# A change to a kernel

A Trainium2 kernel in raw Bass. Each change is traced through the code before it is run; then its result is given, and at the end why.

## The inputs

From the reference program:

~~~python
D_MODEL = 1024
BATCH = 1
SEQ = 512
DEPTH = 2
DEC_BATCH = 1
DEC_SEQ = 64
PAST_LEN = 256
CHUNK = 64
QBLK = 128
HEAD_DIM = 64
N_HEADS = D_MODEL // 128
BRANCH_W = N_HEADS * HEAD_DIM
N_BRANCH = 3
N_IDX = 4
IDX_DIM = 64
TOPK_MAX = 256
ROT_DIM = HEAD_DIM // 4
ROPE_THETA = 500000.0
D_FF = ((8 * D_MODEL // 3 + 255) // 256) * 256
CONV_W = 3
FORGET_BIAS = 2.0
EPS = 1e-6
NEG = -1e30
IN_SIZES = (BRANCH_W, HEAD_DIM, HEAD_DIM, N_IDX * IDX_DIM, IDX_DIM, N_IDX,
            BRANCH_W, BRANCH_W, BRANCH_W,
            BRANCH_W, BRANCH_W, BRANCH_W, N_HEADS)
IN_W = sum(IN_SIZES)
kernel_name = 'hybrid_stream_encoder_dsa_stickbreak_fox_step'
_drawn_inputs = setup_inputs
def setup_inputs(seed: int = 0) -> dict:
    key = jax.random.key(seed)
    ks = jax.random.split(key, 24)
    f32 = jnp.float32
    nrm = lambda k, shape, scale=1.0: scale * jax.random.normal(k, shape, f32)
    F2 = 2 * D_FF
    return {
        'x_prompt': nrm(ks[0], (BATCH, SEQ, D_MODEL)),
        'x_sample': nrm(ks[1], (DEC_BATCH, DEC_SEQ, D_MODEL)),
        'cache_a_k': nrm(ks[2], (DEPTH, DEC_BATCH, PAST_LEN, HEAD_DIM)),
        'cache_a_v': nrm(ks[3], (DEPTH, DEC_BATCH, PAST_LEN, HEAD_DIM)),
        'cache_a_idx_k': nrm(ks[4], (DEPTH, DEC_BATCH, PAST_LEN, IDX_DIM)),
        'cache_b_k': nrm(ks[5], (DEPTH, DEC_BATCH, PAST_LEN, N_HEADS, HEAD_DIM)),
        'cache_b_v': nrm(ks[6], (DEPTH, DEC_BATCH, PAST_LEN, N_HEADS, HEAD_DIM)),
        'cache_c_k': nrm(ks[7], (DEPTH, DEC_BATCH, PAST_LEN, N_HEADS, HEAD_DIM)),
        'cache_c_v': nrm(ks[8], (DEPTH, DEC_BATCH, PAST_LEN, N_HEADS, HEAD_DIM)),
        'cache_c_logf': jax.nn.log_sigmoid(FORGET_BIAS + nrm(ks[9], (DEPTH, DEC_BATCH, PAST_LEN, N_HEADS))),
        'state_ffn_conv': nrm(ks[10], (DEPTH, DEC_BATCH, CONV_W - 1, F2)),
        'norm_mix': 1.0 + nrm(ks[11], (DEPTH, D_MODEL), 0.02),
        'w_in': nrm(ks[12], (DEPTH, D_MODEL, IN_W), D_MODEL ** -0.5),
        'b_f': FORGET_BIAS + nrm(ks[13], (DEPTH, N_HEADS), 0.5),
        'w_branch': nrm(ks[14], (DEPTH, N_BRANCH, BRANCH_W, D_MODEL), BRANCH_W ** -0.5),
        'w_gate': nrm(ks[15], (DEPTH, D_MODEL, N_BRANCH * D_MODEL), D_MODEL ** -0.5),
        'w_out': nrm(ks[16], (DEPTH, D_MODEL, D_MODEL), D_MODEL ** -0.5),
        'norm_ffn': 1.0 + nrm(ks[17], (DEPTH, D_MODEL), 0.02),
        'w_up': nrm(ks[18], (DEPTH, D_MODEL, F2), D_MODEL ** -0.5),
        'conv_w': nrm(ks[19], (DEPTH, CONV_W, F2), CONV_W ** -0.5),
        'conv_b': nrm(ks[20], (DEPTH, F2), 0.02),
        'w_down': nrm(ks[21], (DEPTH, D_FF, D_MODEL), D_FF ** -0.5),
        'norm_final': 1.0 + nrm(ks[22], (D_MODEL,), 0.02),
    }
def setup_inputs(seed=0):
    import zlib
    import numpy as np
    out = dict(_drawn_inputs(seed))
    spreads = {}
    factors = {}
    for name, (base, spread) in spreads.items():
        noise = np.random.default_rng([zlib.crc32(name.encode()), seed]).standard_normal(out[name].shape)
        drawn = base * np.exp(spread * noise) if base else spread * noise
        out[name] = __import__('jax').numpy.asarray(drawn.astype(out[name].dtype))
    for name, factor in factors.items():
        out[name] = (out[name] * factor).astype(out[name].dtype)
    return out
~~~

## The kernel

This version passes the check below. Parts that the changes do not touch are left out, as marked.

~~~python
from contextlib import ExitStack
import concourse.bass as bass
from concourse import mybir
F32 = mybir.dt.float32
F32R = mybir.dt.float32r
BF16 = mybir.dt.bfloat16
ALU = mybir.AluOpType
ACT = mybir.ActivationFunctionType
AX_X = mybir.AxisListType.X
P = 128
D_MODEL = 1024
KD = D_MODEL // P
# ... lines 13 to 15 left out
T = TP + TS
HALF = T // 2
PAST = 256
KEYS = T + PAST
HD = 64
HEADS = 8
# ... lines 22 to 31 left out
ROT = 16
# ... lines 33 to 35 left out
B, C, A = 0, 1, 2
# ... lines 37 to 48 left out
RAW_SLOTS = 2
# ... lines 50 to 71 left out
PAIRS = HEADS // 2
# ... lines 73 to 75 left out
SP_Z, SP_S, SP_X = 1024, (1280, 1408, 1792), 1920
STAGE = ((0, 1024), (1024, 2048), (2048, 2560), (2560, 2944))
I_SEG = ((0, 512, 640), (1024, 384, 256), (1792, 256, 0))
# ... lines 79 to 84 left out
def encoder(nc, xT, w, const, masks, par, ki_past, v_past, bc_k_past, bc_v_past, lf_past,
            y, o_ki, o_k, o_v, o_av, o_lf, o_conv):
    with ExitStack() as ctx:
        def sb(name, shape, dt=F32):
            return ctx.enter_context(nc.sbuf_tensor(name, shape, dt))
        def shared(*groups):
            made, size = [], 0
            for group in groups:
                with ExitStack() as stage:
                    made += [stage.enter_context(nc.sbuf_tensor(n, s, d)) for n, s, d in group]
                words = 0
                for _, s, d in group:
                    n = 1
                    for m in s[1:]:
                        n *= m
                    words += n // 2 if d == BF16 else n
                size = max(size, words)
            sb(groups[0][0][0] + "_space", [P, size])
            return made
        x = sb("x", [P, KD, T])
        xh = sb("xh", [P, KD, T], F32R)
        xl = sb("xl", [P, KD, T], F32R)
        q, k, v, g, _, oh, _, ol, ah, al = shared(
            [("q", [P, 4, T], F32), ("k", [P, 4, KEYS], F32), ("v", [P, 7, HEADS * HD], F32),
             ("g", [P, KD, T], F32)],
# ... lines 110 to 124 stand in the diff
            [("before_xp", [P, 2944 + 2 * T], F32), ("xp", [P, KD, 2 * TS], F32R)])
        scores = sb("scores", [P, 1152])
        scores_s = sb("scores_s", [P, PAST + TS])
        top8 = sb("top8", [P, 4, 8])
        raw = [sb(f"raw{i}", [P, 1024]) for i in range(RAW_SLOTS)]
# ... lines 130 to 134 left out
        cf, _, tri = shared(
# ... lines 136 to 152 left out
        clf, one8, nf = zf[0:HEADS, 4 * T:4 * T + PAST], zf[0:HEADS, 2600:2600 + TP], zf[0:HEADS, 3136:3136 + KEYS]
        part16 = zf[0:HEADS, 4 * T:4 * T + KEYS // 2].bitcast(BF16)
        dbank = [ctx.enter_context(nc.psum_tensor(f"d{i}", [P, 1024], F32)) for i in range(2)]
        ab = ctx.enter_context(nc.psum_tensor("ab", [P, 4, 512], F32))
        dv = [d[:, 512 - HALF:512 + HALF] for d in dbank]
        dhalf = [[d[:, 512 - HALF:512], d[:, 512:512 + HALF]] for d in dbank]
        norm_out = [ab[:, 0, 512 - HALF:512], ab[:, 1, 0:HALF]]
        norm_both = ab[:].rearrange("p a b -> p (a b)")[:, 512 - HALF:512 + HALF]
        iq1_out = [ab[:, 2, 512 - HALF:512], ab[:, 3, 0:HALF]]
        iq1_both = ab[:].rearrange("p a b -> p (a b)")[:, 1536 - HALF:1536 + HALF]
        turned_small = ab[:, 0, 0:5 * TURNED]
        def sem(name):
            return ctx.enter_context(nc.semaphore(name))
# ... lines 166 to 172 stand in the diff
        dfree = [sem("dfree0"), sem("dfree1")]
        shifted, norms, acc_ready, lns, rstd_ready, iq1_taken, xh_ready = map(sem, (
            "shifted", "norms", "acc_ready", "lns", "rstd_ready", "iq1_taken", "xh_ready"))
        xl_ready = [sem("xl_even"), sem("xl_odd")]
        first_squares, last_square, last_sum = sem("first_squares"), sem("last_square"), sem("last_sum")
        first_half, last_x, samples_paired = sem("first_half"), sem("last_x"), sem("samples_paired")
        roped = sem("roped")
        past_i, past_b, past_c = sem("past_i"), sem("past_b"), sem("past_c")
        v_taken, v_ready, small_turned, small_taken = sem("v_taken"), sem("v_ready"), sem("small_turned"), sem("small_taken")
        logf_mm, ly_ready, lt_ready, logf_ready, fparts_ready = map(sem, (
            "logf_mm", "ly_ready", "lt_ready", "logf_ready", "fparts_ready"))
# ... lines 184 to 189 stand in the diff
        z_ready, gate_lns, gate_subs = sem("z_ready"), sem("gate_lns"), sem("gate_subs")
        hb_ready, taps, conv_done, silu_done, act_ready, ah_ready, al_ready = map(sem, (
            "hb_ready", "taps", "conv_done", "silu_done", "act_ready", "ah_ready", "al_ready"))
        st_ki, st_k, st_v, st_small, st_lf, st_conv, st_y = map(sem, (
            "st_ki", "st_k", "st_v", "st_small", "st_lf", "st_conv", "st_y"))
        layer_stored = sem("layer_stored")
        conv_rows, y_ready = sem("conv_rows"), sem("y_ready")
        dve_steps, act_steps, pool_steps = sem("dve_steps"), sem("act_steps"), sem("pool_steps")
# ... lines 198 to 217 left out
        ntri, none = tri[:, 0:P], tri[:, P:2 * P]
# ... lines 219 to 230 left out
        block = ctx.enter_context(nc.Block())
        @block.sync
        def _(sp):
# ... lines 234 to 244 stand in the diff
                sp.dma_start(raw[u % 2][:], w[u]).then_inc(landed[u % 2], 16)
                if u == 2:
                    sp.dma_start(w1[:, 0:M_END], masks).then_inc(s_masks, 16)
                if u == 3:
                    for a, rows in in_rows(const[:, C_COS:C_END]):
                        sp.dma_start(cf[a:a + 8, C_COS:C_END], rows).then_inc(s_angles, 16)
                if u == 7:
                    sp.dma_start(pr[:, R_CW:R_END], par[:, R_CW:R_END]).then_inc(s_taps, 16)
                if u % UNITS == 5:
                    l = u // UNITS
                    if l:
                        sp.wait_ge(idx_added, l * 8)
                    for a, rows in in_rows(ki_past[l:l + 1].rearrange("a p t n -> (a p) t n")):
                        sp.dma_start(k2[a:a + 8, :, T:KEYS], rows).then_inc(past_k2, 16)
                if u % UNITS == 9:
                    l = u // UNITS
                    sp.wait_ge(roped, l * 8 + 1)
# ... lines 262 to 272 stand in the diff
            n = [0]
            def square(j):
                if j == 0:
                    pool.tensor_tensor(sumsq[:], x[:, 0, :], x[:, 0, :], ALU.mult).then_inc(pool_steps, 1)
# ... lines 277 to 280 left out
                pool.tensor_tensor(sq[:], x[:, j, :], x[:, j, :], ALU.mult).then_inc(pool_steps, 1)
                n[0] += 1
                pool.wait_ge(pool_steps, n[0])
                pool.tensor_tensor(sumsq[:], sumsq[:], sq[:], ALU.add).then_inc(pool_steps, 1)
                n[0] += 1
            def low_z(l, kk):
                pool.wait_ge(xh_ready, (l * 3 + 1) * KD + kk + 1)
                pool.tensor_tensor(xl[:, kk, :], z[:, kk, :], xh[:, kk, :].bitcast(F32), ALU.subtract).then_inc(xl_ready[1], 1)
            for l in range(LAYERS):
# ... lines 290 to 294 left out
                for m in (B, C):
# ... lines 296 to 301 left out
                    pool.dma_start(ov[:, 0:TP, :].rearrange("a (t p) n -> (a p) t n", p=P), v[:, 0:4, :]).then_inc(st_v, 16)
                    pool.dma_start(ov[:, TP:T, :].rearrange("a p n -> (a p) n"), v[0:TS, 4, :]).then_inc(st_v, 16)
                    if m == B:
                        for p in range(PAIRS):
# ... lines 306 to 311 stand in the diff
                    wait_taken(pool, l, D_OUT + j)
                    square(j)
                pool.wait_ge(pool_steps, n[0])
                pool.sem_inc(acc_ready, 1)
                for f in range(2):
                    with pool.Fori(0, FH) as i:
                        pool.wait_ge(ah_ready, l * FT + f * FH + i + 1)
                        pool.tensor_tensor(al[:, bass.ds(i, 1), :].rearrange("p a n -> p (a n)"), at[:],
                                           ah[:, bass.ds(i, 1), :].rearrange("p a n -> p (a n)").bitcast(F32),
                                           ALU.subtract).then_inc(al_ready, 1)
# ... lines 322 to 337 left out
        def _(act):
            steps = [0]
            split = [0]
            def high_parts(l, upto, at_chunk=None):
                while split[0] <= upto:
                    c = split[0]
                    high_part(l * CHUNKS, l * (UNITS // 2), c)
# ... lines 345 to 353 stand in the diff
                if v_ + in_half in TURNED_UNITS:
                    act.activation(as_turned(wh[:, c % SPLIT_SLOTS, :], 0), as_stored(stored, 0), ACT.Copy)
                    act.activation(as_turned(wh[:, c % SPLIT_SLOTS, :], 1), as_stored(stored, 1), ACT.Copy).then_inc(high_done, 1)
                else:
                    act.activation(wh[:, c % SPLIT_SLOTS, :], stored, ACT.Copy).then_inc(high_done, 1)
            def shift(tile, half):
                for a in range(0, P, 32):
                    b = a + 32 if a % 64 == 0 else a - 32
                    ins = act.activation(half[a:a + 32, :], tile[b:b + 32, :], ACT.Copy)
                ins.then_inc(shifted, 1)
            def rsqrt_of(count, part=slice(0, T)):
                act.wait_ge(norms, count)
                act.activation(rstd[:, part], norm_both[:, part], ACT.Ln, bias=eps[:], scale=1.0 / D_MODEL).then_inc(lns, 1)
                act.wait_ge(lns, count)
                act.activation(rstd[:, part], rstd[:, part], ACT.Exp, scale=-0.5).then_inc(rstd_ready, 1)
            def round_x(kk, gain):
                act.activation(xh[:, kk, :], x[:, kk, :], ACT.Copy, scale=gain).then_inc(xh_ready, 1)
            def round_z(l, kk):
                act.wait_ge(z_ready, l * KD + kk + 1)
                act.activation(xh[:, kk, :], z[:, kk, :], ACT.Copy).then_inc(xh_ready, 1)
            def gate_ln(l, m, h):
                wait_taken(act, l, D_G[m] + 2 * h)
                part = tmp[:]
                act.activation(part, g[:, h, :], ACT.Abs).then_inc(act_steps, 1)
                steps[0] += 1
                act.wait_ge(act_steps, l * ACT_STRIDE + steps[0])
                act.activation(part, part, ACT.Exp, scale=-1.0).then_inc(act_steps, 1)
                steps[0] += 1
                act.wait_ge(act_steps, l * ACT_STRIDE + steps[0])
                act.activation(part, part, ACT.Ln, bias=1.0).then_inc(gate_lns, 1)
            def gate_exp(l, m, h):
                act.wait_ge(gate_subs, l * 24 + 8 * m + h + 1)
                act.activation(g[:, h, :], g[:, h, :], ACT.Exp).then_inc(gates_ready, 1)
            act.preload_act_table_set("natural_log_exp_and_others")
            act.wait_ge(s_par, 16)
# ... lines 389 to 396 stand in the diff
                act.activation(z[:, kk, :] if kk else sumsq[:], x[:, kk, :], ACT.Square).then_inc(first_squares, 1)
                if kk in (4, 5):
                    high_part(0, 0, kk)
            for l in range(LAYERS):
# ... lines 401 to 417 left out
                act.dma_start(k[:, :, T:KEYS], bc_k_past[2 * l:2 * l + 1].rearrange("a p t n -> (a p) t n")).then_inc(past_b, 16)
# ... lines 419 to 428 left out
                for m in (B, C, A):
                    if m == C:
                        act.wait_ge(chunks, chunks_done(l, 2 * U_BR[B] + KD))
                        act.dma_start(k[:, :, T:KEYS], bc_k_past[2 * l + 1:2 * l + 2].rearrange("a p t n -> (a p) t n")).then_inc(past_c, 16)
# ... lines 433 to 435 left out
                    if m == B:
                        for pair in range(2):
                            for s in range(4):
# ... lines 439 to 443 left out
                                if s < 3:
                                    a, n, _ = I_SEG[s]
# ... lines 446 to 448 left out
                                else:
                                    act.activation(w1[:, I_SAMPLES:I_SAMPLES + PAST + TS], ab[:, 2, 0:PAST + TS], ACT.Relu).then_inc(relus, 1)
# ... lines 451 to 462 left out
                    for p in range(PAIRS):
                        cg = 2 * U_G[m] + 4 * p
                        if m == B:
                            t3 = l * 3 * PAIRS + 3 * p
                            at_step = {}
                            def soft_abs(s):
                                act.wait_ge(zs, t3 + s + 1)
                                a, b = YZX[s]
                                act.activation(w1[:, a:b], slot_of(m, s), ACT.Abs).then_inc(act_steps, 1)
                                steps[0] += 1
                                at_step[s] = steps[0]
                            def soft_exp(s):
                                act.wait_ge(act_steps, here + at_step[s])
                                a, b = YZX[s]
                                act.activation(w1[:, a:b], w1[:, a:b], ACT.Exp, scale=-1.0).then_inc(act_steps, 1)
                                steps[0] += 1
                                at_step[s] = steps[0]
                            def soft_ln(s):
                                act.wait_ge(act_steps, here + at_step[s])
                                a, b = YZX[s]
                                act.activation(w1[:, a:b], w1[:, a:b], ACT.Ln, bias=1.0).then_inc(soft, 1)
                            def weigh(s):
                                act.wait_ge(sufs, t3 + s + 1)
                                if p:
                                    act.wait_ge(pvs, l * 3 * PAIRS + p)
                                a, b = YZX[s]
                                act.activation(w2[:, a:b], slot_of(m, s), ACT.Exp).then_inc(atts, 1)
                            if p:
                                high_parts(l, cg + 3)
                            for n_, step_ in enumerate((soft_abs, soft_exp, soft_ln)):
# ... lines 493 to 500 left out
                            soft_abs(2)
                            soft_exp(2)
                            soft_ln(2)
# ... lines 504 to 509 stand in the diff
                            gate_exp(l, m, 2 * p)
                            weigh(2)
                            high_parts(l, cg + 6)
                            continue
                        first_pair = m == C and p == 0
                        t4 = l * 8 * PAIRS + 4 * (PAIRS * (m - C if m == C else 1) + p)
# ... lines 516 to 538 left out
                        def turn_step(s):
                            act.wait_ge(turned, t4 + s + 1)
                            if s == 0:
                                act.wait_ge(pvs, l * 3 * PAIRS + PAIRS * m + p)
                            a, b = STAGE[s]
                            o = 512 if s == 3 else 0
                            act.activation(w2[:, a:b], dbank[1 - gate_bank(m)][:, o:o + b - a], ACT.Copy).then_inc(pts, 1)
# ... lines 546 to 598 left out
                def silu(f, i):
                    act.wait_ge(conv_done, START + 2 * (l * FT + f * FH + i) + 1)
                    act.activation(cv[:, 0, :], cv[:, 0, :], ACT.Silu).then_inc(silu_done, 1)
                def round_a(f, i):
                    act.wait_ge(act_ready, START + l * FT + f * FH + i + 1)
                    act.activation(ah[:, bass.ds(i, 1), :].rearrange("p a n -> p (a n)"), at[:], ACT.Copy).then_inc(ah_ready, 1)
# ... lines 605 to 611 left out
                if l == 0:
                    act.wait_ge(s_taps, 16)
# ... lines 614 to 634 left out
            def prescale(half, j):
                part = slice(HALF * half, HALF * half + HALF)
                act.activation(z[:, j, part], x[:, j, part], ACT.Copy, scale=pr[:, R_GE + j:R_GE + j + 1]).then_inc(prescaled, 1)
# ... lines 638 to 641 left out
            for half in range(2):
# ... lines 643 to 645 left out
                act.wait_ge(last_x, half + 1)
# ... lines 647 to 649 left out
        def _(dve):
# ... lines 651 to 656 left out
            def settle():
                dve.wait_ge(dve_steps, base[0] + steps[0])
            def low_part(before, c, in_half=0):
                dve.wait_ge(high_done, before + c + 1)
                stored = raw[(c // 2) % 2][:, (c % 2) * 512:(c % 2) * 512 + 512]
                highs, lows = wh[:, c % SPLIT_SLOTS, :].bitcast(F32), wl[:, c % SPLIT_SLOTS, :]
                if c // 2 + in_half in TURNED_UNITS:
                    dve.tensor_tensor(as_turned(lows, 0), as_stored(stored, 0), as_turned(highs, 0), ALU.subtract)
                    dve.tensor_tensor(as_turned(lows, 1), as_stored(stored, 1), as_turned(highs, 1), ALU.subtract).then_inc(low_done, 1)
                else:
                    dve.tensor_tensor(lows, stored, highs, ALU.subtract).then_inc(low_done, 1)
# ... lines 668 to 687 left out
            def rope(l, n, tile, half):
                dve.wait_ge(shifted, l * 7 + n + 1)
                step(dve.tensor_tensor(tile, tile, cf[:, C_COS:C_COS + T], ALU.mult))
                step(dve.tensor_tensor(half, half, cf[:, C_SIN:C_SIN + T], ALU.mult))
                settle()
                dve.tensor_tensor(tile, tile, half, ALU.add).then_inc(roped, 1)
            def plus(l, p, s):
                dve.wait_ge(soft, (l * PAIRS + p) * 3 + s + 1)
# ... lines 696 to 698 left out
            def sums_of(l, p):
                plus(l, p, 0)
                dve.tensor_copy(hi[:, 0:1024], w1[:, 0:1024]).then_inc(sp_his, 1)
# ... lines 702 to 704 left out
                dve.tensor_tensor(lo[:, 1024:1920], w1[:, 1024:1920], hi[:, 1024:1920].bitcast(F32), ALU.subtract).then_inc(sp_los, 1)
            def stage_of(l, m, p, s):
                return l * 8 * PAIRS + 4 * (PAIRS * (0 if m == C else 1) + p) + s + 1
            def max_step(l, m, p, s):
                dve.wait_ge(ss, stage_of(l, m, p, s))
                if s == 0:
                    last = dve.reduce_max(nm[:, 0:2], ab[:, 0:2, :], AX_X, negate=True)
                elif s == 1:
                    dve.reduce_max(nm[:, 2:4], ab[:, 2:4, 0:128], AX_X, negate=True)
                    last = dve.reduce_max(nm[:, 4:6], ab[:, 2:4, 128:512], AX_X, negate=True)
                elif s == 2:
                    last = dve.reduce_max(nm[:, 6:8], ab[:, 0:2, 0:256], AX_X, negate=True)
                else:
                    last = dve.reduce_max(nm[:, 8:9], ab[:, 2, 0:384], AX_X, negate=True)
                last.then_inc(maxes, 1)
            def scale_step(l, m, p, s):
                dve.wait_ge(exps, stage_of(l, m, p, s))
                c0, c1 = ((0, 2), (2, 6), (6, 8), (8, 9))[s]
                step(dve.reciprocal(ri[:, c0:c1], rs[:, c0:c1]))
                settle()
                for i in range(2):
                    a = STAGE[s][0]
                    if s == 0:
                        a += 512 * i
                        last = dve.tensor_scalar(w1[:, a:a + 512], w1[:, a:a + 512], ri[:, i:i + 1], None, ALU.mult)
                    elif s == 1:
                        a += 512 * i
                        dve.tensor_scalar(w1[:, a:a + 128], w1[:, a:a + 128], ri[:, 2 + i:3 + i], None, ALU.mult)
                        last = dve.tensor_scalar(w1[:, a + 128:a + 512], w1[:, a + 128:a + 512], ri[:, 4 + i:5 + i], None, ALU.mult)
                    elif s == 2:
                        a += 256 * i
                        last = dve.tensor_scalar(w1[:, a:a + 256], w1[:, a:a + 256], ri[:, 6 + i:7 + i], None, ALU.mult)
                    elif i == 0:
                        last = dve.tensor_scalar(w1[:, a:a + 384], w1[:, a:a + 384], ri[:, 8:9], None, ALU.mult)
                last.then_inc(scaled, 1)
            def split_high(p):
                dve.tensor_copy(oh[:, p, :], q[:, p, :]).then_inc(oh_ready, 1)
            def split_low(l, m, p):
                dve.wait_ge(oh_ready, l * 12 + 4 * m + p + 1)
                dve.tensor_tensor(ol[:, p, :], q[:, p, :], oh[:, p, :].bitcast(F32), ALU.subtract).then_inc(ol_ready, 1)
            def take_output(l, m, p):
                dve.wait_ge(pvs, l * 3 * PAIRS + PAIRS * m + p + 1)
                dve.tensor_copy(q[:, p, :], o_bank(m)).then_inc(o_ready, 1)
                return l * 3 * PAIRS + PAIRS * m + p + 1
# ... lines 749 to 751 left out
            def gate_sub(l, m, h):
                dve.wait_ge(gate_lns, l * 24 + 8 * m + h + 1)
                dve.scalar_tensor_tensor(g[:, h, :], g[:, h, :], 0.0, tmp[:], ALU.min, ALU.subtract).then_inc(gate_subs, 1)
            step(dve.memset(fparts[:], 0.0))
            step(dve.memset(eps[:], EPS))
            step(dve.memset(av[64:P, 4, :], 0.0))
            settle()
# ... lines 759 to 766 stand in the diff
                dve.wait_ge(first_squares, kk + 1)
                settle()
                step(dve.tensor_tensor(sumsq[:], sumsq[:], z[:, kk, :], ALU.add))
                if kk in (4, 5):
                    low_part(0, kk)
            settle()
            dve.sem_inc(acc_ready, 1)
            first = steps[0]
            def pair_samples():
                dve.tensor_copy(xp[:, :, 0:TS], xh[:, :, TP:T].bitcast(F32))
                dve.tensor_copy(xp[:, :, TS:2 * TS], xl[:, :, TP:T].bitcast(F32)).then_inc(samples_paired, 1)
            def constants():
# ... lines 779 to 783 left out
                dve.tensor_copy(cb[:], w1[:, 0:M_END]).then_inc(s_bf, 1)
            for l in range(LAYERS):
# ... lines 786 to 796 left out
                dve.scalar_tensor_tensor(iq[:, 1, :], iq1_both, 0.125, rstd[:], ALU.mult, ALU.mult).then_inc(iq1_taken, 1)
# ... lines 798 to 813 left out
                for r, row in enumerate(ROWS):
# ... lines 815 to 819 left out
                for s in range(2):
                    for r in range(2):
                        ins = dve.tensor_copy(k2[64 * r:64 * r + 64, s, 0:T], z[64 * s:64 * s + 64, 7, :])
                ins.then_inc(roped, 1)
                low_parts(l, 11)
                rope(l, 1, iq[:, 0, :], scores[:, 0:T])
# ... lines 826 to 836 stand in the diff
                step(dve.scalar_tensor_tensor(spf, ly, 0.0, lt, ALU.max, ALU.add))
                settle()
                dve.tensor_scalar(lfo, spf, -1.0, None, ALU.mult).then_inc(logf_ready, 1)
                take_query(l, B, 1)
                low_parts(l, 15)
                def forget_sums():
                    dve.wait_ge(past_i, 32 * (l + 1))
                    step(dve.tensor_tensor_scan(nf[:, 0:TP], one8, spf[:, 0:TP], 0.0, ALU.mult, ALU.add))
                    step(dve.tensor_tensor_scan(nf[:, T:KEYS], one8[:, 0:PAST], clf, 0.0, ALU.mult, ALU.subtract))
                    settle()
                    step(dve.tensor_tensor_scan(nf[:, TP:T], one8[:, 0:TS], spf[:, TP:T], nf[:, KEYS - 1:KEYS], ALU.mult, ALU.add))
                    settle()
# ... lines 849 to 857 left out
                def index_adds(pair, s):
                    dve.wait_ge(relus, l * 8 + 4 * pair + s + 1)
                    for i in range(2 if s < 3 else 1):
# ... lines 861 to 865 left out
                        if pair or i:
                            dve.wait_ge(idx_added, l * 14 + (7 * pair + I_ADDS[s] - 1 if i else I_ADDS[s]))
                            dve.scalar_tensor_tensor(dst, src, wt, dst, ALU.mult, ALU.add).then_inc(idx_added, 1)
                        else:
                            dve.tensor_scalar(dst, src, wt, None, ALU.mult).then_inc(idx_added, 1)
                for m in (B, C, A):
                    for j in range(2 if m == B else 0, 4):
# ... lines 873 to 884 left out
                        if m == C and j == 0:
                            pair_samples()
                        low_parts(l, 2 * U_Q[m] + 2 * j + 5)
                        if m == A and j:
                            rope(l, 2 + j, q[:, j - 1, :], scores[:, T * ((j - 1) % 2):T * ((j - 1) % 2) + T])
                        if m == A and j == 2:
                            max_step(l, m, 0, 0)
                    if m == B:
                        dve.wait_ge(idx_added, l * 14 + 14)
                        step(dve.tensor_copy(w1[0:TS, 0:PAST + TS], scores_s[TS:P, :]))
                        settle()
# ... lines 896 to 901 stand in the diff
                        step(dve.memset(chosen[0:TS, 1344:1408], NEG))
                        settle()
                    if m != A:
                        for n in range(7):
# ... lines 906 to 916 left out
                        dve.scalar_tensor_tensor(v[0:TS, 4, :], values[0:TS, 0:512], rt[0:TS, 5:6], v[0:TS, 4, :], ALU.mult, ALU.add).then_inc(dfree[D_V[m] % 2], 1)
# ... lines 918 to 952 left out
                    for p in range(PAIRS):
                        cg = 2 * U_G[m] + 4 * p
                        if m == B:
# ... lines 956 to 960 left out
                                sums_of(l, p)
                            if p:
                                gate_sub(l, m, 2 * p - 1)
                            gate_take(l, m, 2 * p)
# ... lines 965 to 971 stand in the diff
                            if p == PAIRS - 1:
                                dve.wait_ge(st_k, 16 * (2 * l + m + 1))
                                for o in range(p):
                                    split_high(o)
                            top_round(2 * p)
                            if p < PAIRS - 1:
# ... lines 978 to 980 left out
                        if p:
                            max_step(l, m, p, 0)
# ... lines 983 to 989 left out
                        if p or m == A:
                            scale_step(l, m, p, 1)
# ... lines 992 to 997 left out
                        if m == C:
                            top_round(8 + 2 * p)
                        low_parts(l, cg + 4)
# ... lines 1001 to 1010 stand in the diff
                                top_round(9 + 2 * p)
                            else:
                                dve.wait_ge(st_k, 16 * (2 * l + m + 1))
                                for o in range(p):
# ... lines 1015 to 1018 left out
                    o = take_output(l, m, PAIRS - 1)
                    dve.wait_ge(o_ready, o)
                    split_high(PAIRS - 1)
# ... lines 1022 to 1056 left out
                for j in range(KD):
# ... lines 1058 to 1063 left out
                    dve.tensor_tensor(x[:, j, :], x[:, j, :], dv[d % 2], ALU.add).then_inc(dfree[d % 2], 1)
# ... lines 1065 to 1072 left out
                dve.tensor_tensor(sumsq[:], sumsq[:], tmp[:], ALU.add).then_inc(last_sum, 1)
# ... lines 1074 to 1078 left out
                if l == 0:
                    dve.wait_ge(s_taps, 16)
                def ffn_low(f, i, c):
                    low_part(l * CHUNKS + f * (2 * U_HALF) + 4 * i, 2 * U_UP + 4 + c)
                def take_up(f, i, s):
# ... lines 1084 to 1088 left out
                    dve.tensor_tensor(hb[:, s, 516:580], hv[:, 512:576], rstd[:, 512:576], ALU.mult).then_inc(hb_ready, 1)
# ... lines 1090 to 1092 left out
                def convolve(f, i, s):
# ... lines 1094 to 1096 left out
                    dve.scalar_tensor_tensor(cv[:, s, :], hb[:, s, 1:T + 3], pr[:, bass.ds(R_CW + CONV * row + 1, 1)],
                                             cv[:, s, :], ALU.mult, ALU.add).then_inc(dve_steps, 1)
                    dve.wait_ge(dve_steps, now + 1)
                    dve.scalar_tensor_tensor(cv[:, s, :], hb[:, s, 0:T + 2], pr[:, bass.ds(R_CW + CONV * row, 1)],
                                             cv[:, s, :], ALU.mult, ALU.add).then_inc(conv_done, 1)
                for f in range(2):
                    with dve.Fori(0, FH) as i:
# ... lines 1104 to 1116 left out
                        dve.tensor_tensor(at[:, TP:T], cv[:, 0, TP + 2:T + 2], cv[:, 1, TP + 2:T + 2], ALU.mult).then_inc(act_ready, 1)
                    last = f and l == LAYERS - 1
                    for j in range(KD - last):
# ... lines 1120 to 1128 left out
                        dve.tensor_tensor(x[:, j, :], x[:, j, :], dv[d % 2], ALU.add).then_inc(dfree[d % 2], 1)
# ... lines 1130 to 1136 left out
            def end_half(half):
                part = slice(HALF * half, HALF * half + HALF)
                dve.tensor_tensor(x[:, KD - 1, part], x[:, KD - 1, part], dv[(D_DOWN + KD - 1) % 2][:, part], ALU.add).then_inc(last_x, 1)
                dve.wait_ge(last_x, half + 1)
                dve.tensor_tensor(tmp[:, part], x[:, KD - 1, part], x[:, KD - 1, part], ALU.mult).then_inc(last_sum, 1)
            def final(half, a, b):
                part = slice(HALF * half, HALF * half + HALF)
                dve.wait_ge(prescaled, KD * half + b)
                root = rstd[:, part].unsqueeze(1).broadcast_to((P, b - a, HALF))
                dve.tensor_tensor(z[:, a:b, part], z[:, a:b, part], root, ALU.mult).then_inc(y_ready, 1)
# ... lines 1147 to 1159 left out
        def _(pe):
# ... lines 1161 to 1179 left out
            def norm_sum(count):
# ... lines 1181 to 1185 left out
                sum_half(1, sumsq).then_inc(norms, 1)
# ... lines 1187 to 1197 left out
            def gate_blocks(l, m, h, blocks):
                d = gate_bank(m)
                for kk in blocks:
                    if kk == 0:
                        pe.wait_ge(dfree[d], freed(l, D_G[m] + 2 * h))
                    c, n = 2 * U_G[m] + 2 * h + kk // 4, kk % 4
                    if n == 0:
                        pe.wait_ge(low_done, l * CHUNKS + c + 1)
                    hi_w, lo_w = wh[:, c % SPLIT_SLOTS, n * P:n * P + P], wl[:, c % SPLIT_SLOTS, n * P:n * P + P]
                    for w_, r_, first, last in ((hi_w, xh, True, False), (hi_w, xl, False, False), (lo_w, xh, False, True)):
                        for half in range(2):
                            ins = pe.matmul(dhalf[d][half], w_, r_[:, kk, HALF * half:HALF * half + HALF],
                                            start=first and kk == 0, stop=last and kk == KD - 1)
                    if n == 3:
                        ins.then_inc(chunks, 1)
            def branch_first(l, m):
# ... lines 1214 to 1232 left out
                pe.wait_ge(o_ready, l * 3 * PAIRS + PAIRS * m + PAIRS)
# ... lines 1234 to 1255 left out
            for l in range(LAYERS):
# ... lines 1257 to 1306 left out
                for m in (B, C, A):
                    spare = dbank[1 - gate_bank(m)]
                    def val(h, t):
                        return av[:, t, :] if m == A else v[:, t, h * HD:(h + 1) * HD]
                    if m == B:
# ... lines 1312 to 1322 left out
                        def logits_z(p):
# ... lines 1324 to 1329 left out
                            pe.matmul(sample_at[0], identb, sample_mask2, start=False, stop=False, skip_group_check=True).then_inc(zs, 1)
# ... lines 1331 to 1336 left out
                        def sums_y():
                            for i in range(2):
                                for part, last in ((hi, False), (lo, True)):
# ... lines 1340 to 1342 left out
                                    pe.matmul(ab[:, i, 256:384], none, sp3, start=False, stop=last, skip_group_check=True)
                                    ins = pe.matmul(ab[:, i, 384:512], ntri, sp3, start=False, stop=last, skip_group_check=True)
                            ins.then_inc(sufs, 1)
                        def sums_z():
                            for part, last in ((hi, False), (lo, True)):
                                for i in range(2):
                                    pe.matmul(ab[:, 2 + i, 0:256], ntri, part[:, SP_Z + 512 * i:SP_Z + 512 * i + 256], start=False, stop=False, skip_group_check=True)
                                    pe.matmul(ab[:, 2 + i, P:256], none, part[:, 512 * i + 384:512 * i + 512], start=False, stop=last, skip_group_check=True)
                                for j, after in enumerate(((), (2, 0), (0,))):
                                    ins = pe.matmul(sample_at[j], ntri, part[:, SP_S[j]:SP_S[j] + P], start=False, stop=last and not after, skip_group_check=True)
                                    for u in after:
                                        ins = pe.matmul(sample_at[j], none, part[:, SP_S[u]:SP_S[u] + P], start=False, stop=last and u == 0, skip_group_check=True)
# ... lines 1355 to 1365 stand in the diff
                                for i in range(2):
                                    ins = pe.matmul(spare[:, 512 * i:512 * i + 512], ntri, part[:, 512 * i:512 * i + 512], start=False, stop=last, skip_group_check=True)
                            ins.then_inc(sufs, 1)
                        def values(p):
                            for t in range(4):
                                n = TP - t * P
                                for i, r in enumerate(ROWS):
                                    a = (SP_X + 512 * i, 512 * i, SP_Z + 512 * i, 512 * i + 384)[t]
                                    pe.matmul(spare[r, t * P:TP], val(2 * p + i, t), w2[:, a:a + n], start=t == 0, stop=t == 3, skip_group_check=True)
                            for j in range(3):
                                for i, r in enumerate(ROWS):
# ... lines 1377 to 1404 left out
                        for p in range(PAIRS):
# ... lines 1406 to 1413 left out
                            else:
# ... lines 1415 to 1420 left out
                                gate_blocks(l, m, 2 * p, range(0, 4))
                                pe.wait_ge(o_ready, l * 3 * PAIRS + p)
                                logits_x(p)
                                gate_blocks(l, m, 2 * p, range(4, 8))
                            pe.wait_ge(sp_los_pool, b + 1)
# ... lines 1426 to 1434 stand in the diff
                        pe.wait_ge(atts, l * 3 * PAIRS + 3 * PAIRS)
                        values(PAIRS - 1)
                    else:
                        base4 = l * 8 * PAIRS + 4 * PAIRS * (0 if m == C else 1)
                        def keys(r, p):
                            return k2[r, 0, :] if m == A else k[r, p, :]
                        def bias(out, h, t, n):
                            if m == A:
                                c0 = (0, 128, 384, 768)[t]
                                return pe.matmul(out, identb, chosen[:, c0:c0 + n], start=False, stop=True, skip_group_check=True)
                            pe.matmul(out, cb[:, M_SEL + h * P:M_SEL + (h + 1) * P], fparts[:, 0:n], start=False, stop=False, skip_group_check=True)
                            return pe.matmul(out[:, n - P:n], identb, cb[:, M_CA:M_CA + P], start=False, stop=True, skip_group_check=True)
# ... lines 1447 to 1470 left out
                        def scores_samples(p):
# ... lines 1472 to 1474 left out
                            if m == A:
                                pe.matmul(ab[:, 2, 0:384], ident2, chosen[:, 1280:1664], start=False, stop=True, skip_group_check=True).then_inc(ss, 1)
# ... lines 1477 to 1480 left out
                            pe.matmul(ab[:, 2, 0:P], ident2, cb[:, M_CAN:M_CAN + P], start=False, stop=True, skip_group_check=True).then_inc(ss, 1)
# ... lines 1482 to 1500 left out
                        if m == C:
# ... lines 1502 to 1508 left out
                            for j in (2, 3):
                                wait_taken(pe, l, D_Q[C] + j)
                            wait_taken(pe, l, D_K[C])
# ... lines 1512 to 1525 left out
                        for p in range(PAIRS):
# ... lines 1527 to 1529 left out
                            if p:
                                pe.wait_ge(o_ready, l * 3 * PAIRS + PAIRS * m + p)
# ... lines 1532 to 1608 left out
def _constants(np):
# ... lines 1610 to 1615 left out
    half = ROT // 2
# ... lines 1617 to 1663 left out
        for m, kk, vv in ((B, bk, bv), (C, ck, cvv)):
# ... lines 1665 to 1704 left out
    ins = {
        "xT": xs.T.reshape(KD, P, T).transpose(1, 0, 2),
        "w": _stream(np, *map(f, (w_in, w_branch, w_gate, w_out, w_up, w_down))),
        "const": const,
        "masks": masks,
        "par": par,
# ... lines 1711 to 1729 left out
    yy, ki, kk, vv, avv, lf, cs = (r[f"out_{n}"] for n in outs)
    yy = yy.transpose(2, 1, 0).reshape(T, D_MODEL)
    ki = ki.transpose(0, 2, 1)
    kk = kk.reshape(LAYERS, 2, P, 4, T).transpose(1, 0, 4, 3, 2).reshape(2, LAYERS, T, HEADS, HD)
# ... lines 1734 to 1739 left out
~~~

## The check

Each version is built for the chip and then run in the instruction-level simulator with its race detector on. The run must end, and the outputs must be finite and agree with the reference within bounds. A version can fail by a data race, a semaphore race, a deadlock, NaN or inf, wrong values, a read of memory that it has not written, or a refusal by the build. The simulator fills memory that was never written with NaN and refuses most reads of bytes that still belong to an earlier tile. The race detector takes semaphore waits and drains, with what follows from them, as order. Queue order serves between TensorE's matmuls and transposes, except in the row-tile case below; on another engine it does not order a compute instruction's write after an earlier compute instruction's read, whatever the distance. It also counts as data races, when nothing orders them, two engines on one PSUM bank and 32-partition quadrant, reads included; two matmuls from different row tiles of one tiling mode into one bank and quadrant; and two Pool instructions in which different Q7 cores both read or both write the same 16 partitions, the cores being counted from each operand's start partition. A wait on an engine's compute instruction covers its earlier compute instructions. Most reads of SBUF or PSUM bytes last written under another tensor's name are refused, padding included.

## Change 1, to the kernel above

~~~diff
--- before.py
+++ after.py
@@ -110,15 +110,17 @@
             [("over_q", [P, 4 * T], F32), ("oh", [P, 4, T], F32R), ("rest_of_k", [P, 4 * PAST], F32),
              ("ol", [P, 4, T], F32R)],
             [("ah", [P, FH, T], F32R), ("al", [P, FH, T], F32R)])
-        k2, _, chosen = shared(
+        k2, _, r1h, _, chosen = shared(
             [("k2", [P, 2, KEYS], F32)],
+            [("under_r1h", [P, KEYS], F32), ("r1h", [P, 2, 384], F32R)],
             [("over_k2", [P, KEYS], F32), ("chosen", [P, 1664], BF16)])
         av = sb("av", [P, 7, HD])
         z, hi, lo, sample_q = shared(
             [("z", [P, KD, T], F32)],
             [("hi", [P, 1920], F32R), ("lo", [P, 1920], F32R), ("sample_q", [P, PAIRS, 2 * TS], F32)])
-        w1, w2, _, iq, sq, sumsq, hb, cv, at, _, hx, _, xp = shared(
+        w1, w2, r1l, _, iq, sq, sumsq, hb, cv, at, _, hx, _, xp = shared(
             [("w1", [P, 2944], F32), ("w2", [P, 2944], F32)],
+            [("r1l", [P, 2, 512], F32R)],
             [("over_w1", [P, 2944], F32), ("iq", [P, 2, T], F32), ("sq", [P, T], F32), ("sumsq", [P, T], F32)],
             [("hb", [P, 2, T + 4], F32), ("cv", [P, 2, T + 2], F32), ("at", [P, T], F32)],
             [("before_hx", [P, 2944 + 1920], F32), ("hx", [P, 1024], F32R)],
@@ -166,7 +168,7 @@
         carrier = sem("carrier")
         s_x = [sem(f"s_x{j}") for j in range(KD)]
         s_par, s_const, s_masks, s_bf = sem("s_par"), sem("s_const"), sem("s_masks"), sem("s_bf")
-        s_taps, first_chunk, prescaled = sem("s_taps"), sem("first_chunk"), sem("prescaled")
+        s_taps, first_chunk, third_chunk, prescaled = sem("s_taps"), sem("first_chunk"), sem("third_chunk"), sem("prescaled")
         s_angles, past_k2 = sem("s_angles"), sem("past_k2")
         landed = [sem(f"landed{i}") for i in range(RAW_SLOTS)]
         high_done, low_done, chunks = sem("high_done"), sem("low_done"), sem("chunks")
@@ -184,6 +186,7 @@
         dots, relus, idx_added, chosen_ready = map(sem, ("dots", "relus", "idx_added", "chosen_ready"))
         zs, soft, sp_his, sp_los, sp_los_pool, late, sufs, atts = map(sem, (
             "zs", "soft", "sp_his", "sp_los", "sp_los_pool", "late", "sufs", "atts"))
+        r1_sums, r1_highs, r1_lows = sem("r1_sums"), sem("r1_highs"), sem("r1_lows")
         sample_apart, sp_hxs = sem("sample_apart"), sem("sp_hxs")
         ss, maxes, exps, scaled, turned, pts = map(sem, ("ss", "maxes", "exps", "scaled", "turned", "pts"))
         pvs, o_ready, oh_ready, ol_ready, gates_ready = map(sem, ("pvs", "o_ready", "oh_ready", "ol_ready", "gates_ready"))
@@ -234,11 +237,12 @@
             sp.dma_start(pr[:, 0:R_CW], par[:, 0:R_CW]).then_inc(s_par, 16)
             sp.dma_start(x[:, 0, :], xT[:, 0, :]).then_inc(s_x[0], 16)
             sp.dma_start(raw[0][:, 0:512], w[0][:, 0:512]).then_inc(first_chunk, 16)
-            sp.dma_start(x[:, 1, :], xT[:, 1, :]).then_inc(s_x[1], 16)
-            sp.dma_start(raw[0][:, 512:1024], w[0][:, 512:1024]).then_inc(landed[0], 16)
-            for j in range(2, KD):
+            for j in range(1, KD):
                 sp.dma_start(x[:, j, :], xT[:, j, :]).then_inc(s_x[j], 16)
-            sp.dma_start(raw[1][:], w[1]).then_inc(landed[1], 16)
+                if j == 3:
+                    sp.dma_start(raw[0][:, 512:1024], w[0][:, 512:1024]).then_inc(landed[0], 16)
+            sp.dma_start(raw[1][:, 0:512], w[1][:, 0:512]).then_inc(third_chunk, 16)
+            sp.dma_start(raw[1][:, 512:1024], w[1][:, 512:1024]).then_inc(landed[1], 16)
             sp.dma_start(cf[:, 0:C_COS], const[:, 0:C_COS]).then_inc(s_const, 16)
             for u in range(2, LAYERS * UNITS):
                 sp.wait_ge(low_done, 2 * u - 2)
@@ -262,11 +266,11 @@
                     for a, rows in in_rows(o_ki[l:l + 1].rearrange("a p n -> (a p) n")):
                         sp.dma_start(rows, ki[a:a + 8]).then_inc(st_ki, 16)
             for half in range(2):
-                for j in range(KD):
-                    sp.wait_ge(y_ready, 3 * half + j // 3 + 1)
+                for n, (i, j) in enumerate(((0, 3), (3, 6), (6, KD))):
+                    sp.wait_ge(y_ready, 3 * half + n + 1)
                     a = HALF * half
-                    sp.dma_start(y[:, j, a:a + HALF], z[:, j, a:a + HALF]).then_inc(st_y, 16)
-            sp.wait_ge(st_y, 32 * KD)
+                    sp.dma_start(y[:, i:j, a:a + HALF], z[:, i:j, a:a + HALF]).then_inc(st_y, 16)
+            sp.wait_ge(st_y, 16 * 6)
             sp.wait_ge(st_ki, 256 * LAYERS)
         @block.gpsimd
         def _(pool):
@@ -306,6 +310,15 @@
                             pool.wait_ge(sp_his, l * PAIRS + p + 1)
                             pool.tensor_tensor(lo[:, 0:1024], w1[:, 0:1024], hi[:, 0:1024].bitcast(F32),
                                                ALU.subtract).then_inc(sp_los_pool, 1)
+                            b = l * PAIRS + p
+                            sp = w1[:, 0:2048].rearrange("p (s i n) -> p s i n", s=2, i=2)
+                            pool.wait_ge(sp_los_pool, b + 1)
+                            pool.tensor_tensor(sp[:, 0, :, 256:384], sp[:, 0, :, 256:384], sp[:, 0, :, 384:512], ALU.add).then_inc(r1_sums, 1)
+                            pool.wait_ge(sp_los, 2 * b + 1)
+                            pool.wait_ge(r1_sums, 2 * b + 1)
+                            pool.tensor_tensor(sp[:, 0, :, 128:384], sp[:, 0, :, 128:384], sp[:, 1, :, 0:256], ALU.add).then_inc(r1_sums, 1)
+                            pool.wait_ge(r1_highs, b + 1)
+                            pool.tensor_tensor(r1l[:, :, 0:384], sp[:, 0, :, 0:384], r1h[:].bitcast(F32), ALU.subtract).then_inc(r1_lows, 1)
                 for kk in range(1, KD, 2):
                     low_z(l, kk)
                 for j in range(KD - 1):
@@ -345,9 +358,9 @@
                     split[0] += 1
             def high_part(before, units_before, c, in_half=0):
                 v_ = c // 2
-                if c == 0:
-                    act.wait_ge(first_chunk, 16)
-                elif c % 2 == 0 or c == 1:
+                if c in (0, 2):
+                    act.wait_ge(third_chunk if c else first_chunk, 16)
+                elif c % 2 == 0 or c in (1, 3):
                     act.wait_ge(landed[v_ % 2], 16 * (units_before + v_ // 2 + 1))
                 act.wait_ge(chunks, before + c + 1)
                 stored = raw[v_ % 2][:, (c % 2) * 512:(c % 2) * 512 + 512]
@@ -389,8 +402,8 @@
             for kk in range(KD):
                 act.wait_ge(s_x[kk], 16)
                 round_x(kk, pr[:, R_GM + kk:R_GM + kk + 1])
-                if kk in (0, 2):
-                    high_part(0, 0, kk // 2)
+                if kk in (0, 3):
+                    high_part(0, 0, kk // 3)
             high_part(0, 0, 2)
             high_part(0, 0, 3)
             for kk in range(KD):
@@ -504,6 +517,8 @@
                             if p:
                                 gate_exp(l, m, 2 * p - 1)
                             high_parts(l, cg + 5)
+                            act.wait_ge(r1_sums, 2 * (l * PAIRS + p) + 2)
+                            act.activation(r1h[:], w1[:, 0:1024].rearrange("p (i n) -> p i n", i=2)[:, :, 0:384], ACT.Copy).then_inc(r1_highs, 1)
                             gate_ln(l, m, 2 * p)
                             weigh(0)
                             weigh(1)
@@ -759,8 +774,8 @@
             dve.wait_ge(s_par, 16)
             for kk in range(KD):
                 low_x(0, 0, kk, pr[:, R_GM + kk:R_GM + kk + 1])
-                if kk in (0, 2):
-                    low_part(0, kk // 2)
+                if kk in (0, 3):
+                    low_part(0, kk // 3)
             low_part(0, 2)
             low_part(0, 3)
             for kk in range(1, KD):
@@ -826,11 +841,11 @@
                 low_parts(l, 12)
                 take_query(l, B, 0)
                 low_parts(l, 13)
-                rope(l, 2, iq[:, 1, :], scores[:, T:2 * T])
                 dve.wait_ge(logf_mm, l + 1)
                 bias = pr[0:HEADS, R_BF + l:R_BF + l + 1]
                 dve.tensor_scalar(z[0:HEADS, 0, 0:TP], ab[0:HEADS, 1, :], bias, -1.0, ALU.add, ALU.mult)
                 dve.tensor_scalar(z[0:HEADS, 0, TP:T], ab[0:HEADS, 2, 0:TS], bias, -1.0, ALU.add, ALU.mult).then_inc(ly_ready, 1)
+                rope(l, 2, iq[:, 1, :], scores[:, T:2 * T])
                 step(dve.memset(one8, 1.0))
                 low_parts(l, 14)
                 dve.wait_ge(lt_ready, l + 1)
@@ -896,6 +911,8 @@
                         step(dve.tensor_tensor(scores_s[0:TS, :], scores_s[0:TS, :], w1[0:TS, 0:PAST + TS], ALU.add))
                         for end in (256, 640, 1152):
                             step(dve.memset(scores[0:64, end - 64:end], NEG))
+                        settle()
+                    if m == C:
                         step(dve.memset(chosen[:], 0.0))
                         settle()
                         step(dve.memset(chosen[0:64, 64:128], NEG))
@@ -965,7 +982,8 @@
                             plus(l, p, 2)
                             dve.tensor_copy(hx[:], w1[:, SP_X:SP_X + 1024]).then_inc(sp_hxs, 1)
                             low_parts(l, cg + 4)
-                            dve.wait_ge(late, l * PAIRS + p + 1)
+                            dve.wait_ge(sufs, 3 * (l * PAIRS + p) + 2)
+                            dve.wait_ge(sp_hxs, l * PAIRS + p + 1)
                             dve.tensor_tensor(lo[:, 0:1024], w1[:, SP_X:SP_X + 1024], hx[:].bitcast(F32), ALU.subtract).then_inc(sp_los, 1)
                             gate_sub(l, m, 2 * p)
                             low_parts(l, cg + 5)
@@ -1001,10 +1019,10 @@
                         max_step(l, m, p, 2)
                         scale_step(l, m, p, 2)
                         gate_take(l, m, 2 * p)
+                        max_step(l, m, p, 3)
+                        scale_step(l, m, p, 3)
                         if m == A and p == 0:
                             rope(l, 6, q[:, 3, :], scores[:, T:2 * T])
-                        max_step(l, m, p, 3)
-                        scale_step(l, m, p, 3)
                         low_parts(l, cg + 5)
                         if m == C:
                             if p < PAIRS - 1:
@@ -1355,11 +1373,8 @@
                             ins.then_inc(sufs, 1)
                         def later_x():
                             for i in range(2):
-                                for part in (hi, lo):
-                                    o = spare[:, 512 * i:512 * i + 512]
-                                    pe.matmul(o[:, P:512], none, part[:, 512 * i:512 * i + 384], start=False, stop=False, skip_group_check=True)
-                                    pe.matmul(o[:, 2 * P:512], none, part[:, SP_Z + 512 * i:SP_Z + 512 * i + 256], start=False, stop=False, skip_group_check=True)
-                                    ins = pe.matmul(o[:, 3 * P:512], none, part[:, 512 * i + 384:512 * i + 512], start=False, stop=False, skip_group_check=True)
+                                for part in (r1h, r1l):
+                                    ins = pe.matmul(spare[:, 512 * i + P:512 * i + 512], none, part[:, i, 0:384], start=False, stop=False, skip_group_check=True)
                             ins.then_inc(late, 1)
                         def sums_x():
                             for part, last in ((hx, False), (lo, True)):
@@ -1426,9 +1441,10 @@
                             pe.wait_ge(sp_los, 2 * b + 1)
                             sums_y()
                             sums_z()
+                            gate_blocks(l, m, 2 * p + 1, range(0, 3))
                             pe.wait_ge(sp_hxs, b + 1)
+                            pe.wait_ge(r1_lows, b + 1)
                             later_x()
-                            gate_blocks(l, m, 2 * p + 1, range(0, 3))
                             pe.wait_ge(sp_los, 2 * b + 2)
                             sums_x()
                             gate_blocks(l, m, 2 * p + 1, range(3, 8))
~~~

### Trace

1. Hunks in order.
 - Shared spaces: `r1h` [P,2,384] F32R joins the `k2` space; `r1l` [P,2,512] F32R joins the `w1` space.
 - Semaphores `third_chunk`, `r1_sums`, `r1_highs`, `r1_lows` are added.
 - SP start: the second half of `raw[0]` goes after x3, and `raw[1]` is loaded in halves.
 - SP end: six `y` stores replace sixteen.
 - Pool: three operations per B pair on `w1`, `r1h`, `r1l`.
 - ACT: waits in `high_part`, chunk 1 at kk 3, and a copy into `r1h`. DVE: chunk 1 at kk 3 too.
 - DVE: rope 2 moves after `ly_ready`; the `chosen` memsets move to m == C; the wait on `late` becomes `sufs` and `sp_hxs`; rope 6 moves after stage 3.
 - PE: `later_x` has 4 matmuls instead of 12, and three gate blocks go before it.

2. Unpacking and addresses. The `k2` groups give 1+2+2 = 5 tensors for five names. The `w1` groups give 2+1+4+3+2+2 = 14 for fourteen names. T = 576 and KEYS = 832. `r1h` takes words 832..1599 of a 1664-word space, so it lies over `k2[:, 1, :]` and `chosen`. `r1l` starts at word 0 of `w1`. Neither space grows.

3. Does the Pool arithmetic equal the old matmuls? `sp[:, s, i, n]` is `w1` word 1024s+512i+n. The old code added y[0:384] to columns 128:512, z[0:256] to 256:512, and y[384:512] to 384:512. With R = y[0:384], z belongs at R[128:384] and the last part at R[256:384]. The two adds do exactly that. Reads of z touch 1024..1279 and 1536..1791, not the samples at 1280 or the X part at 1920. The PE range `512 * i + P:512 * i + 512` is 384 wide, matching `part[:, i, 0:384]`.

4. Pool order, b = 0. The lo subtraction posts `sp_los_pool` 1. Add 1 waits for it, so writing `w1` after that read is ordered, and `sp_his` 1 covers DVE's read of y. Add 2 waits `sp_los` 1 (DVE finished z and read it) and `r1_sums` 1. ACT waits `r1_sums` 2, writes `r1h`, posts `r1_highs` 1. The subtraction then overwrites ACT's source. At b = 7 the values are 15, 16 and 8; two, one and one increments per pair agree. All operands start at partition 0 in SBUF, so the Q7 cores keep their own partitions.

5. Is the in-place `r1l` write safe? Output and `sp[:, 0, :, 0:384]` share addresses element for element, and `r1h` is disjoint. PE reads only 0:384, written under `r1l`. The next pair's `w1` is written first by `soft_abs`, after `zs`. PE posts that only after the previous loop body, which contains `later_x`. That body also waits `r1_lows`, so the Pool reads of z are covered too. The same chain protects `r1h` from ACT's next copy.

6. Does `r1h` destroy live `k2` data? Only the s = 1 plane is hit; A uses `k2[r, 0, :]`. The other reader is the index dots. DVE waits all `relus` and `idx_added` 14 before pair 0; its `sp_los` leads through Pool to ACT's write. Closed. The ki store waits only `roped` l*8+1, the value before the k2 copy's increment, so it does not take its data from `k2`.

7. `chosen` at C. DVE has passed `take_output(l, B, 3)`, whose `pvs` comes from values issued after the last `later_x`. So the memsets follow every access of `r1h`. Did a B `top_round` write `chosen`? Its body is left out. Rounds 0 to 7 run in B and 8 to 15 in C; nothing printed writes `chosen` in B, and the printed reads of it are in A. The doubt stays small.

8. DVE overwriting `lo[:, 0:1024]`. Its readers are now `sums_y` and `sums_z`; both precede `sufs` 3b+2. `later_x` no longer reads hi or lo. `sp_hxs` b+1 orders the read of `hx` after DVE's own write. `weigh(2)` overwrites the `hx` bytes only after the third `sufs`, behind `sums_x`. Increments of `sp_los` remain ordered because both are on DVE's compute instructions; `sufs` also implies PE passed 2b+1.

9. Can the PE order deadlock? Gate blocks 0..2 of head 2p+1 wait for `gate_take(2p)`, which DVE issues before `hx`, and for low chunk cg+2, earlier than the cg+4 DVE does before its `sufs` wait. Pool needs only the early DVE sums and ACT's copy; ACT's copy needs only Pool. ACT then proceeds to `gate_ln`. No cycle appears. The gate writes the other dbank. `later_x` follows `logits_x` and precedes `sums_x`, so accumulation with start=False has its base.

10. Start chunks. c = 0 waits `first_chunk`, 1 waits `landed[0]`, 2 waits `third_chunk`, 3 waits `landed[1]` at 16*(0+0+1) = 16. Each has one DMA. The u = 3 load waits `low_done` 4. `kk // 3` gives 0 and 1 in both engines.

11. What of layer 1 with c = 2? If `high_part(CHUNKS, UNITS // 2, 2)` were called, its wait would already be met and it would race with the DMA. The same would hold for c = 0 before the change, which passes the race detector. So layer 1 does not reach chunk 0 by that form. Chunks 0 to 5 of layer 0 are done ahead of the loop, which fits a layer body starting past 5, with the next layer's first chunks counted on beyond CHUNKS. The lines that would prove this for c = 2 are left out; this is the main remaining risk.

12. Moved ropes. Rope 2 now follows a wait on `logf_mm`; a cycle needs PE to demand rope 2 before that matmul. The logf result occupies ab banks 1 and 2, which the index dots also use, and ACT's relus stand in the m loop. Placing those dots first is unlikely, though the PE lines are left out. Rope 6 feeds `q[:, 3, :]`, pair 3; stage 3 of pair 0 uses pair 0. The number of `roped` increments is unchanged.

13. Stores. `y_ready` 1, 2, 3 match the old j//3 grouping over (0,3), (3,6), (6,8). Six DMAs give 96 = 16*6.

14. Weighing. The riskiest new access is the Pool write of `r1l` over `w1`, closed by `pool.wait_ge(r1_highs, b + 1)` and PE's `r1_lows` wait. No printed line shows a fault. The hidden numbering of layer 1's first chunks and hidden PE waits around the ropes leave some chance of a race or deadlock. The forecast is a pass.

Verdict before the run: it passes the check (chance of passing: 80 in 100).

### Result

The version passed the check. It also gave the right result on a Trainium2 chip.

## Why change 1 passed

A near version failed with a semaphore race:

~~~text
SemaphoreRace: SP (I-63) increments semaphore 114:first_chunk from 16 to 32 and is not ordered after Activation (I-1102)'s wait for it >= 16, which can be met by SP (I-54) (incremented it to 16) and also by this update: on hardware the wait may pass after either.
~~~

From that version to this one:

~~~diff
--- before.py
+++ after.py
@@ -169,5 +169,5 @@
         s_x = [sem(f"s_x{j}") for j in range(KD)]
         s_par, s_const, s_masks, s_bf = sem("s_par"), sem("s_const"), sem("s_masks"), sem("s_bf")
-        s_taps, first_chunk, prescaled = sem("s_taps"), sem("first_chunk"), sem("prescaled")
+        s_taps, first_chunk, third_chunk, prescaled = sem("s_taps"), sem("first_chunk"), sem("third_chunk"), sem("prescaled")
         s_angles, past_k2 = sem("s_angles"), sem("past_k2")
         landed = [sem(f"landed{i}") for i in range(RAW_SLOTS)]
@@ -242,5 +242,5 @@
                 if j == 3:
                     sp.dma_start(raw[0][:, 512:1024], w[0][:, 512:1024]).then_inc(landed[0], 16)
-            sp.dma_start(raw[1][:, 0:512], w[1][:, 0:512]).then_inc(first_chunk, 16)
+            sp.dma_start(raw[1][:, 0:512], w[1][:, 0:512]).then_inc(third_chunk, 16)
             sp.dma_start(raw[1][:, 512:1024], w[1][:, 512:1024]).then_inc(landed[1], 16)
             sp.dma_start(cf[:, 0:C_COS], const[:, 0:C_COS]).then_inc(s_const, 16)
@@ -360,5 +360,5 @@
                 v_ = c // 2
                 if c in (0, 2):
-                    act.wait_ge(first_chunk, 8 * c + 16)
+                    act.wait_ge(third_chunk if c else first_chunk, 16)
                 elif c % 2 == 0 or c in (1, 3):
                     act.wait_ge(landed[v_ % 2], 16 * (units_before + v_ // 2 + 1))
~~~

The easiest place to break was the startup loading. Chunks 0 and 2 are now both loaded as half-tiles, by DMAs that SP issues with no wait between them. In the passing version each has its own semaphore: `raw[0][:, 0:512]` raises `first_chunk`, `raw[1][:, 0:512]` raises `third_chunk`, and ACT runs `act.wait_ge(third_chunk if c else first_chunk, 16)`. One DMA therefore supplies each of these counts.

The near version raised `first_chunk` from both DMAs and waited for `8 * c + 16`, which is 16 for c = 0 and 32 for c = 2. The message names SP (I-54), which brings it to 16, SP (I-63), which brings it to 32, and Activation (I-1102), whose wait for 16 either can meet. The Trainium skill's DMA page gives the rule: a DMA's 16 is made of increments from engines that finish independently, so two in flight on one semaphore can fill a count before the first has landed. ACT could then read chunk 0 incomplete; that harm on a chip was not run.

The new Pool sums hold too. `pool.wait_ge(r1_highs, b + 1)` keeps the write of `r1l` over `w1` behind ACT's read, and PE waits `r1_lows` before `later_x`.

The trace in hindsight. The forecast was right. Step 10 decided it: it paired chunks 0 to 3 with four waits, one startup DMA each, though it did not name the hazard of a shared semaphore. One reason in step 9 is too strong: ACT's copy into `r1h` does not need only Pool, since it stands after `high_parts(l, cg + 5)`, and `high_part` waits for `landed` and for PE's `chunks`. The number of split slots that keeps this clear of a cycle is in left-out lines, and the pass shows that no deadlock came of it. Steps 7, 11 and 12 rested on left-out lines: the body and some calls of `top_round`, the chunk numbering of layer 1, and PE's waits around rope 2. The pass settles for the checker that none of these brings a race, deadlock or wrong value. The step 11 argument from c = 0 did not by itself cover c = 2.

To carry over. When a startup load is split into more DMAs that are in flight together, check that each DMA whose arrival is awaited separately has its own semaphore, since a higher threshold on a shared one leaves the lower wait open to the later DMA's increments.
